# A change to a kernel

A Trainium2 kernel in Tile for eight cores. Each change is traced through the code before it is run; then its result is given, and at the end why.

## The inputs

From the reference program:

~~~python
D_MODEL = 2048
BATCH = 1
SEQ = 256
DEPTH = 1
CHUNK = 64
N_META = 16
LEFT_PAD = CHUNK - N_META
Q_BLOCK = 128
MLA_HEADS = 16
Q_LORA = 512
KV_LORA = 512
QK_NOPE = 128
QK_ROPE = 64
V_HEAD = 128
MLA_WIDTH = MLA_HEADS * V_HEAD
MLA_SCALE = (QK_NOPE + QK_ROPE) ** -0.5
RET_HEADS = 8
RET_DK = 256
RET_DV = 256
RET_WIDTH = RET_HEADS * RET_DV
ROPE_BASE = 10000.0
IN_SIZES = (Q_LORA, KV_LORA, QK_ROPE, RET_HEADS * RET_DK, RET_HEADS * RET_DK, RET_WIDTH, RET_WIDTH, D_MODEL, D_MODEL)
IN_WIDTH = sum(IN_SIZES)
N_GROUPS = 4
EXPERTS_PER_GROUP = 8
N_EXPERTS = N_GROUPS * EXPERTS_PER_GROUP
TOP_K = 2
D_FF_EXPERT = 512
MOE_BLOCK = 128
ALPHA = (2.0 * DEPTH) ** 0.25
BETA = (8.0 * DEPTH) ** -0.25
LN_EPS = 1e-5
kernel_name = 'hybrid_mla_retention_hmoe_deepnorm'
_drawn_inputs = setup_float32
def setup_float32(seed: int = 0) -> dict:
    key = jax.random.key(0)
    ks = jax.random.split(key, 24)
    f32 = jnp.float32
    def nrm(k, shape, scale):
        return jax.random.normal(k, shape, f32) * scale
    return {
        'x': nrm(ks[0], (BATCH, SEQ, D_MODEL), 1.0),
        'meta': nrm(ks[1], (N_META, D_MODEL), 1.0),
        'ln_in_g': 1.0 + nrm(ks[2], (D_MODEL,), 0.02),
        'ln_in_b': nrm(ks[3], (D_MODEL,), 0.02),
        'w_in': nrm(ks[4], (DEPTH, D_MODEL, IN_WIDTH), D_MODEL ** -0.5),
        'w_uq': nrm(ks[5], (DEPTH, Q_LORA, MLA_HEADS * (QK_NOPE + QK_ROPE)), Q_LORA ** -0.5),
        'w_ukv': nrm(ks[6], (DEPTH, KV_LORA, MLA_HEADS * (QK_NOPE + V_HEAD)), KV_LORA ** -0.5),
        'cq_g': 1.0 + nrm(ks[7], (DEPTH, Q_LORA), 0.02),
        'ckv_g': 1.0 + nrm(ks[8], (DEPTH, KV_LORA), 0.02),
        'ret_gn_g': 1.0 + nrm(ks[9], (DEPTH, RET_WIDTH), 0.02),
        'w_pa': nrm(ks[10], (DEPTH, MLA_WIDTH, D_MODEL), BETA * MLA_WIDTH ** -0.5),
        'w_pb': nrm(ks[11], (DEPTH, RET_WIDTH, D_MODEL), BETA * RET_WIDTH ** -0.5),
        'w_out': nrm(ks[12], (DEPTH, D_MODEL, D_MODEL), BETA * D_MODEL ** -0.5),
        'ln1_g': 1.0 + nrm(ks[13], (DEPTH, D_MODEL), 0.02),
        'ln1_b': nrm(ks[14], (DEPTH, D_MODEL), 0.02),
        'w_group': nrm(ks[15], (DEPTH, D_MODEL, N_GROUPS), D_MODEL ** -0.5),
        'b_group': nrm(ks[16], (DEPTH, N_GROUPS), 0.01),
        'w_expert': nrm(ks[17], (DEPTH, D_MODEL, N_EXPERTS), D_MODEL ** -0.5),
        'b_expert': nrm(ks[18], (DEPTH, N_EXPERTS), 0.01),
        'w1': nrm(ks[19], (DEPTH, N_EXPERTS, D_MODEL, D_FF_EXPERT), D_MODEL ** -0.5),
        'w3': nrm(ks[20], (DEPTH, N_EXPERTS, D_MODEL, D_FF_EXPERT), D_MODEL ** -0.5),
        'w2': nrm(ks[21], (DEPTH, N_EXPERTS, D_FF_EXPERT, D_MODEL), BETA * D_FF_EXPERT ** -0.5),
        'ln2_g': 1.0 + nrm(ks[22], (DEPTH, D_MODEL), 0.02),
        'ln2_b': nrm(ks[23], (DEPTH, D_MODEL), 0.02),
    }
def setup_float32(seed=0):
    import zlib
    import numpy as np
    out = dict(_drawn_inputs(seed))
    spreads = {}
    factors = {'w_uq': 2.671,
     'cq_g': 8.0,
     'ckv_g': 8.0,
     'ret_gn_g': 32.166,
     'b_expert': 16.603,
     'ln2_g': 22.495,
     'ln2_b': 22.981,
     'b_group': 40.806}
    for name, (base, spread) in spreads.items():
        noise = np.random.default_rng([zlib.crc32(name.encode()), seed]).standard_normal(out[name].shape)
        drawn = base * np.exp(spread * noise) if base else spread * noise
        out[name] = __import__('jax').numpy.asarray(drawn.astype(out[name].dtype))
    for name, factor in factors.items():
        out[name] = (out[name] * factor).astype(out[name].dtype)
    return out
def setup_inputs():
    return {k: jnp.asarray(v).astype(jnp.bfloat16) for k, v in setup_float32(0).items()}
~~~

## The kernel

This version passes the check below. Parts that the changes do not touch are left out, as marked.

~~~python
import numpy as np
import ml_dtypes
import concourse.bass as bass
import concourse.tile as tile
from concourse import mybir
from concourse.kernels.custom_comms.mesh import (
    tile_mesh_allgather_device,
    tile_mesh_alltoall_device,
)
F32 = mybir.dt.float32
BF16 = mybir.dt.bfloat16
H16 = mybir.dt.float16
U32 = mybir.dt.uint32
ALU = mybir.AluOpType
ACT = mybir.ActivationFunctionType
AX = mybir.AxisListType
NC = 8
GROUPS = [list(range(NC))]
D = 2048
KT = 16
NX = 256
NM = 16
NT = NX + NM
EPS = 1e-5
ALPHA = 2.0 ** 0.25
MLA_SCALE = 192.0 ** -0.5
CAP = 64
ARENA = 190 * 1024
DEPTH_Q = 4
PAYF = NT // 2 + 4
O_RQ = 1088
O_RK = O_RQ + 2048
O_RV = O_RK + 2048
O_RG = O_RV + 2048
O_GA = O_RG + 2048
O_GB = O_GA + 2048
def input_shard_spec():
    ax = ("core_a", "core_b", "hbm")
    return {
        "w_uq": (None, None, ax),
        "w_ukv": (None, None, ax),
        "w_pa": (None, None, ax),
        "w_pb": (None, None, ax),
        "w_out": (None, ax, None),
        "ret_gn_g": (None, ax),
        "w1": (None, ax, None, None),
        "w3": (None, ax, None, None),
        "w2": (None, ax, None, None),
    }
def _positions():
    pos = np.zeros(NT)
    pos[:NX] = NM + np.arange(NX)
    pos[NX:] = np.arange(NM)
    return pos
def _rope(dim):
    inv = 10000.0 ** (-np.arange(0, dim, 2, dtype=np.float64) / dim)
    ang = inv[:, None] * _positions()[None, :]
    return np.cos(ang), np.sin(ang)
def _consts():
# ... lines 60 to 66 left out
    e["ident"] = np.ascontiguousarray(np.eye(128).astype(np.float16)).view(np.float32)
    selk = np.zeros((24, 6, 128))
    for i in range(6):
        for p in range(128):
            selk[i * 4 + p % 4, i, p] = 1
    selk = selk.reshape(24, -1)
    cb, sb = _rope(256)
    f["cosb"], f["sinb"] = cb, sb
    ca, sa = _rope(64)
    f["cosa"] = np.concatenate([ca] * 4, 0)
# ... lines 77 to 83 left out
    for t in range(2):
        for j in range(2):
            mneg[j, t, :] = np.where(tok_chunk > 2 * t + j, -1e30, 0.0)
    bf["mneg"] = mneg.reshape(2, -1)
    pa = np.zeros((128, 128))
# ... lines 89 to 93 left out
    hf["perma"], hf["permb"] = pa, pb
    hf["upper"] = np.triu(np.ones((128, 128)), 1) - 4096.0 * np.eye(128)
    band = np.zeros((128, 135))
    for p in range(128):
        band[p, 7 + 8 * (p % 16)] = 1
    hf["band"] = band
    f["iota"] = np.broadcast_to(np.arange(CAP) - 4096.0, (128, CAP))
    f["io32"] = np.broadcast_to(np.arange(32), (128, 32))
    f["grp32"] = np.broadcast_to(np.arange(32) // 8, (128, 32))
    hm = np.zeros((128, 2))
    for p in range(128):
        hm[p, (p // 32) % 2] = 1
    f["hmask"] = hm
    dec = np.zeros((8, 128, 3, NX))
    n = np.arange(NX)
    for h in range(8):
        g = 1.0 - 2.0 ** (-5.0 - h)
        for t in range(2):
            m = t * 128 + np.arange(128)
            d = n[None, :] - m[:, None]
            dec[h, :, t, :] = np.where(d >= 0, g ** np.maximum(d, 0), 0.0) / 16.0
        m = np.arange(NM)
        dec[h, :NM, 2, :] = g ** (16 + n[None, :] - m[:, None]) / 16.0
    return bf, hf, f, e, selk, dec.reshape(8, 128, 3 * NX)
def _pack(parts, dt):
    offs, cols, o = {}, [], 0
    for k, v in parts.items():
        offs[k] = (o, v.shape[1])
        cols.append(v)
        o += v.shape[1]
    return offs, np.ascontiguousarray(np.concatenate(cols, 1).astype(dt))
PLACED = {
    "selk": (0, 6, 1536), "lnr": (0, 6, 1024), "cfl": (0, 9, 4872), "dec": (0, 3, 3072), "wr": (0, 8, 1280), "cb": (0, 5, 1344), "ch": (0, 17, 1038), "est": (0, 17, 768),
    "wre": (0, 0, 1024), "wrg": (0, 0, 128), "ones": (0, 9, 256),
    "lnv0": (0, 1, 1024), "lnv1": (0, 1, 1024), "lnv2": (6, 8, 1024), "lnv3": (6, 8, 1024), "lnv4": (6, 17, 1024), "lnv5": (6, 17, 1024),
    "xo": (0, 0, 1024), "xm": (0, 0, 1024), "l0h": (0, 0, 1024), "lmh": (0, 0, 1024), "l0hr": (0, 1, 1024), "lmhr": (0, 3, 512),
    "l0t1": (0, 1, 2048), "lmt1": (0, 0, 2048), "l1t1": (8, 9, 2048), "l2t1": (17, 17, 2048), "sqj": (0, 17, 1024),
    "hall": (0, 6, 8192), "payf": (1, 2, 560), "csq": (1, 1, 1088), "callf": (0, 4, 4480), "h0": (1, 8, 2048),
    "sd": (3, 3, 1536), "kvt": (4, 6, 3072), "qn": (4, 5, 1024), "qrh": (4, 5, 1024), "kn": (5, 5, 1088), "krw": (2, 2, 544), "kro": (2, 5, 544),
    "rot_rq": (2, 3, 1024), "rot_rk": (2, 3, 1088), "rvT": (2, 3, 1088), "rv": (2, 3, 1536), "gT": (3, 4, 2048), "wrp": (3, 4, 2048), "oT": (3, 6, 2048),
    "qr": (4, 5, 512), "prb0": (5, 6, 1088), "prb1": (5, 6, 1088), "gate_ga": (5, 6, 1024), "gate_gb": (6, 6, 1024), "m_pb": (6, 7, 2048), "m_pa": (6, 7, 2048),
    "pT0": (6, 6, 1536), "pT1": (6, 6, 1536), "mT": (6, 7, 1024), "oall1": (3, 6, 8192), "oall0": (4, 6, 8192),
    "part": (7, 8, 8192), "recv": (6, 8, 8192), "l1r": (8, 8, 2048), "h1b": (8, 9, 1024), "h1all": (7, 16, 8192), "hr": (8, 8, 1024), "h1": (8, 17, 2048),
    "P": (9, 9, 1024), "PW": (9, 9, 1024), "xT": (9, 14, 8192), "PWT": (9, 16, 1024), "Y": (12, 16, 8192), "part2": (15, 17, 8192), "recv2": (14, 17, 8192),
    "l2r": (17, 17, 2048), "yo": (17, 17, 1024), "yall0": (16, 17, 4096), "yall1": (16, 17, 4096),
    "w_c": (0, 2, 8192), "w_rq": (0, 2, 8192), "w_rk": (0, 2, 8192), "w_rv": (0, 2, 8192), "w_rg": (0, 3, 8192), "w_lat": (0, 4, 8192), "w_ga": (0, 5, 8192), "w_gb": (0, 6, 8192),
    "w_pb": (0, 6, 8192), "w_pa": (0, 6, 8192), "w_o": (0, 7, 8192),
}
LAST = 17
FIRST_EXPERT_STAGE = 3
class Plan:
    def __init__(self, size):
        self.size, self.placed = size, {}
    def find(self, n, p0, p1):
        busy = sorted((o, o + m) for o, m, q0, q1 in self.placed.values() if q0 <= p1 and p0 <= q1)
        at = 0
        for lo, hi in busy:
            if lo - at >= n:
                break
            at = max(at, hi)
        return at if at + n <= self.size else None
    def add(self, name, n, p0, p1):
        n = -(-n // 32) * 32
        at = self.find(n, p0, p1)
        assert at is not None, f"no room for {name}"
        self.placed[name] = (at, n, p0, p1)
    def add_early(self, name, n, p0, p1):
        for p in range(p0, p1 + 1):
            if self.find(n, p, p1) is not None:
                self.add(name, n, p, p1)
                return p
        raise AssertionError(f"no room for {name}")
def kernel(tc, ins, outs):
    nc = tc.nc
    out = outs[0]
    pid = nc.sync.partition_id()
    cbf, chf, cf, ce, cselk, cdec = _consts()
    obf, abf = _pack(cbf, ml_dtypes.bfloat16)
    ohf, ahf = _pack(chf, np.float16)
    of, af = _pack(cf, np.float32)
    oe, ae = _pack(ce, np.float32)
    d_e = nc.inline_tensor(ae, "cst_e")
    d_sk = nc.inline_tensor(np.ascontiguousarray(cselk.astype(ml_dtypes.bfloat16)), "cst_sk")
    d_oh = nc.inline_tensor(np.ascontiguousarray(np.eye(8).astype(ml_dtypes.bfloat16)), "cst_oh")
    d_bf = nc.inline_tensor(abf, "cst_bf")
    d_hf = nc.inline_tensor(ahf, "cst_hf")
    d_f = nc.inline_tensor(af, "cst_f")
    d_dec = nc.inline_tensor(np.ascontiguousarray(cdec.astype(np.float32)), "cst_dec")
    with (
        tc.sbuf_pool(name="const", bufs=1) as cp,
        tc.sbuf_pool(name="act", bufs=1) as ap,
        tc.sbuf_pool(name="tmp", bufs=2) as tp,
        tc.sbuf_pool(name="tq", bufs=6) as tq,
        tc.sbuf_pool(name="arena", bufs=1) as ar,
        tc.psum_pool(name="ps", bufs=8) as pp,
    ):
        _n = [0]
        def psum(dt=F32):
            _n[0] += 1
            return pp.tile([128, 2048 // (4 if dt == F32 else 2)], dt, name=f"ps{_n[0]}", tag="ps")
        plan = Plan(ARENA)
        for nm, (p0, p1, n) in sorted(PLACED.items(), key=lambda kv: -kv[1][2]):
            plan.add(nm, n, p0, p1)
        order = []
        for pr_ in range(2):
            for e in (2 * pr_, 2 * pr_ + 1):
                order += [(f"w{x}_{e}_{half}", 10 + e + pr_) for half in range(2) for x in (1, 3)]
            order += [(f"w2_{e}_{half}", 12 + 3 * pr_) for e in (2 * pr_, 2 * pr_ + 1) for half in range(2)]
        loads, stage = {}, FIRST_EXPERT_STAGE
        for nm, last in order:
            stage = plan.add_early(nm, 8192, stage, last)
            loads.setdefault(stage, []).append(nm)
        def A(shape, dt, name):
            if name not in plan.placed:
                return ap.tile(shape, dt, name=name)
            return ar.tile(shape, dt, name=name, offset=plan.placed[name][0])
        wexp = {}
        def start_stage(p):
            for nm in loads.get(p, ()):
                x, e, half = nm[1], int(nm[3]), int(nm[5])
                t = A([128, 4096], BF16, nm)
                if x == "2":
                    v = t[:].rearrange("p (f c) -> p f c", f=4)
                    wload(v, ins["w2"][0, e, :, half * 1024:(half + 1) * 1024].rearrange("(f p) c -> p f c", p=128))
                else:
                    v = t[:].rearrange("p (k c) -> p k c", k=KT)
                    wload(v, ins["w" + x][0, e, :, half * 256:(half + 1) * 256].rearrange("(k p) c -> p k c", p=128))
                wexp[nm] = v
        _e = [0]
        def evac(out_ap, in_ap):
            _e[0] += 1
            if _e[0] % 2:
                nc.vector.tensor_copy(out_ap, in_ap)
            else:
                nc.scalar.copy(out_ap, in_ap)
        issued = []
        gate = []
        def wdma(out_ap, in_ap):
            i = nc.sync.dma_start(out=out_ap, in_=in_ap)
            if len(issued) >= DEPTH_Q:
                tc.add_manual_dep(
                    i.ins, issued[-DEPTH_Q].ins.name,
                    mybir.DependencyInfo(mybir.DependencyClass.Sync, mybir.DependencyReason.DATA))
            while gate:
                tc.add_manual_dep(
                    i.ins, gate.pop().ins.name,
                    mybir.DependencyInfo(mybir.DependencyClass.Sync, mybir.DependencyReason.DATA))
            issued.append(i)
        def wload(t3, src):
            n = t3.shape[1]
            if n >= 4:
                for q in range(4):
                    sl = slice(q * n // 4, (q + 1) * n // 4)
                    wdma(t3[:, sl], src[:, sl])
            else:
                m = t3.shape[2] // 2
                for j in range(n):
                    for q in range(2):
                        sl = slice(q * m, (q + 1) * m)
                        wdma(t3[:, j, sl], src[:, j, sl])
        est = A([128, ae.shape[1]], F32, "est")
        blkm = est[:, oe["blk"][0]:oe["blk"][0] + 128]
        ident = est[:, oe["ident"][0]:oe["ident"][0] + 64].bitcast(H16)
        selk = A([24, 6, 128], BF16, "selk")
        lnr = A([24, 512], BF16, "lnr")
        lnames = ("ln_in_g", "ln_in_b", "ln1_g", "ln1_b", "ln2_g", "ln2_b")
        def lnload(eng, i):
            nm = lnames[i]
            v = ins[nm][:] if nm.startswith("ln_in") else ins[nm][0, :]
            eng.dma_start(out=lnr[i * 4:(i + 1) * 4], in_=v.rearrange("(c n) -> c n", c=4))
        lnload(nc.scalar, 0)
        lnload(nc.scalar, 1)
        nc.scalar.dma_start(out=selk[:].rearrange("p i m -> p (i m)"), in_=d_sk[:, :])
        xo = A([128, 512], BF16, "xo")
        nc.sync.dma_start(out=xo[:], in_=ins["x"][0, bass.ds(pid * 32, 32), :].rearrange("i (c n) -> (i c) n", c=4))
        nc.sync.dma_start(out=est[:], in_=d_e[:, :])
        w_in = ins["w_in"]
        def win_cols(off, n):
            return w_in[0, :, bass.ds(off, n)].rearrange("(k p) c -> p k c", p=128)
        wc = A([128, 4096], BF16, "w_c")
        wc3 = wc[:].rearrange("p (k c) -> p k c", k=KT)
        wdma(wc3[:, :, 0:128], win_cols(pid * 128, 128))
        xm = A([64, 512], BF16, "xm")
        nc.sync.dma_start(out=xm[:], in_=ins["meta"][:, :].rearrange("i (c n) -> (i c) n", c=4))
        wmain = {}
        def load_main(nm, src):
            t = A([128, 4096], BF16, "w_" + nm)
            t3 = t[:].rearrange("p (k c) -> p k c", k=KT)
            wload(t3, src)
            wmain[nm] = t3
        def CB(k):
            if k == "ident":
                return ident
            if k in ohf:
                o, n = ohf[k]
                return ch[:, o:o + n]
            o, n = obf[k]
            return cb[:, o:o + n]
        def CF(k):
            o, n = of[k]
            return cfl[:, o:o + n]
        nhalf = A([128, 1], F32, "nh")
        nc.vector.memset(nhalf[:], -0.5)
        onef = A([128, 1], F32, "onef")
        nc.vector.memset(onef[:], 1.0)
        oneb = A([1, 32], BF16, "oneb")
        nc.vector.memset(oneb[:], 1.0)
        ones = A([128, 128], H16, "ones")
        nc.vector.memset(ones[:], 1.0)
        def rsqrt(ap_, n=1):
            nc.gpsimd.tensor_tensor(ap_, ap_, nhalf[0:ap_.shape[0], 0:1].broadcast_to([ap_.shape[0], n]), op=ALU.pow)
        epsr = A([1, 4], F32, "epsr")
        nc.vector.memset(epsr[:], 0.0)
# ... lines 307 to 311 left out
        def spread(i):
            p = psum()
            rows = 8 if i < 2 else 24
            nc.tensor.matmul(p[:], selk[0:rows, i, :], lnr[0:rows], start=True, stop=True)
            tl = A([128, 512], BF16, f"lnv{i}")
            nc.scalar.copy(tl[:], p[:])
            lnv.append(tl)
# ... lines 319 to 330 left out
            return t1, rs
        spread(0)
        spread(1)
        sqj = A([128, 512], H16, "sqj")
        def ln_in(src, n, nm):
            s2 = A([128, 2], F32, nm + "s2")
            nc.vector.tensor_reduce(s2[0:n, 0:1], src, axis=AX.X, op=ALU.add)
            nc.scalar.activation(sqj[0:n], src, ACT.Square, accum_out=s2[0:n, 1:2])
            t1, rs = ln_tail(src, s2[0:n], n, nm, lnv[0][0:n], 0)
            h16 = A([128, 512], H16, nm + "h")
            nc.vector.scalar_tensor_tensor(h16[0:n], t1[0:n], rs[0:n, 0:1], lnv[1][0:n], op0=ALU.mult, op1=ALU.add)
            hr = A([128, 4 * n], H16, nm + "hr")
            hr4 = hr[:].rearrange("p (j c i) -> p j i c", j=4, c=4)
            for b in range(2):
                pt = psum(H16)
                for j in range(2):
                    nc.tensor.transpose(pt[:, j * n:(j + 1) * n], h16[0:n, (2 * b + j) * 128:(2 * b + j + 1) * 128], ident[0:n, 0:n])
                pt4 = pt[:, 0:2 * n].rearrange("p (j i c) -> p j i c", j=2, c=4)
                ev = (nc.scalar.copy if b else nc.vector.tensor_copy)(hr4[:, 2 * b:2 * b + 2], pt4)
            return t1, rs, hr, ev
        t1_0, rs_0, hr0, ev0 = ln_in(xo[:], 128, "l0")
        hallt = A([128, NC, 512], H16, "hall")
        tile_mesh_allgather_device(tc, hallt[:], hr0[:], "R p f -> S p R f", replica_groups=GROUPS)
        gate.append(ev0)
        load_main("rq", win_cols(pid * 256 + O_RQ, 256))
        wdma(wc3[:, :, 128:192], w_in[0, :, 1024:1088].rearrange("(k p) c -> p k c", p=128))
        load_main("rk", win_cols(pid * 256 + O_RK, 256))
        vec8 = A([8, 128], BF16, "vec8")
        nc.sync.dma_start(out=vec8[0:4], in_=ins["cq_g"][0, :].rearrange("(k p) -> k p", p=128))
        nc.sync.dma_start(out=vec8[4:8], in_=ins["ckv_g"][0, :].rearrange("(k p) -> k p", p=128))
        oh = A([8, 1], BF16, "oh")
        nc.sync.dma_start(out=oh[:], in_=d_oh[bass.ds(pid, 1), :].rearrange("o p -> p o"))
        cfl = A([128, af.shape[1]], F32, "cfl")
        nc.sync.dma_start(out=cfl[:], in_=d_f[:, :])
        ch = A([128, ahf.shape[1]], H16, "ch")
        nc.sync.dma_start(out=ch[:], in_=d_hf[:, :])
        cb = A([2, abf.shape[1]], BF16, "cb")
        nc.sync.dma_start(out=cb[:], in_=d_bf[:, :])
        dec = A([128, 3, NX], F32, "dec")
        nc.sync.dma_start(out=dec[:].rearrange("p t n -> p (t n)"), in_=d_dec[bass.ds(pid, 1), :, :].rearrange("o p n -> p (o n)"))
        gnr = A([2, 128], BF16, "gnr")
        nc.sync.dma_start(out=gnr[:], in_=ins["ret_gn_g"][0, :].rearrange("(j p) -> j p", j=2))
        load_main("rv", win_cols(pid * 256 + O_RV, 256))
        load_main("rg", win_cols(pid * 256 + O_RG, 256))
        wlat = A([128, 4096], BF16, "w_lat")
        wuq = wlat[:, 0:1536].rearrange("p (s c) -> p s c", s=4)
        wukv = wlat[:, 1536:3584].rearrange("p (s c) -> p s c", s=4)
        wdma(wuq, ins["w_uq"][0].rearrange("(s p) c -> p s c", p=128))
        wdma(wukv, ins["w_ukv"][0].rearrange("(s p) c -> p s c", p=128))
        load_main("ga", win_cols(pid * 256 + O_GA, 256))
        load_main("gb", win_cols(pid * 256 + O_GB, 256))
        for nm in ("pb", "pa"):
            load_main(nm, ins["w_" + nm][0].rearrange("(k p) c -> p k c", p=128))
        wo = A([128, 4096], BF16, "w_o")
        wo3 = wo[:].rearrange("p (j c) -> p j c", j=2)
        wload(wo3, ins["w_out"][0].rearrange("(j p) c -> p j c", p=128))
        wr = A([128, 4, 4, 40], BF16, "wr")
        nc.vector.memset(wr[:], 0.0)
        for i in range(2, 6):
            lnload(nc.sync, i)
        wrg = A([128, 4, 4, 4], BF16, "wrg")
        nc.sync.dma_start(out=wrg[:], in_=ins["w_group"][0].rearrange("(c p j) e -> p c j e", c=4, j=4))
        wre = A([128, 4, 4, 32], BF16, "wre")
        nc.sync.dma_start(out=wre[:], in_=ins["w_expert"][0].rearrange("(c p j) e -> p c j e", c=4, j=4))
        nc.gpsimd.tensor_copy(wr[:, :, :, 0:4], wrg[:])
        nc.gpsimd.tensor_copy(wr[:, :, :, 8:40], wre[:])
        rb = A([1, 40], BF16, "rb")
        nc.vector.memset(rb[:], -1e30)
        nc.sync.dma_start(out=rb[:, 0:4], in_=ins["b_group"][0:1, :])
        nc.sync.dma_start(out=rb[:, 8:40], in_=ins["b_expert"][0:1, :])
        _, _, hm, _ = ln_in(xm[:], 64, "lm")
        hv = hallt[:].rearrange("p r (j c i) -> p r j c i", j=4, c=4)
        hmv = hm[:].rearrange("p (j c i) -> p j c i", j=4, c=4)
        def hx(k):
            c, j = divmod(k, 4)
            return hv[:, :, j, c, :]
        def o3(p_ap):
            return p_ap.rearrange("p (r i) -> p r i", r=8)
        def projT(w3, c0, m, meta):
            px = psum()
            for k in range(KT):
                nc.tensor.matmul(o3(px[0:m, 0:NX]), w3[:, k, c0:c0 + m], hx(k), start=k == 0, stop=k == KT - 1)
            if not meta:
                return px, None
            pm = psum()
            for k in range(KT):
                nc.tensor.matmul(pm[0:m, 0:NM], w3[:, k, c0:c0 + m], hmv[:, k % 4, k // 4, :], start=k == 0, stop=k == KT - 1)
            return px, pm
        start_stage(1)
        pg_ = psum()
        nc.tensor.matmul(pg_[:, 0:1], vec8[:], oh[:], start=True, stop=True)
        gsl = A([128, 1], F32, "gsl")
        nc.vector.tensor_copy(gsl[:], pg_[:, 0:1])
        px, pm = projT(wc3, 0, 128, True)
        payf = A([128, PAYF], F32, "payf")
        pay = payf[:, 0:NT // 2].bitcast(H16)
        csq = A([128, NT], F32, "csq")
# ... lines 428 to 444 left out
        def rope_key():
            px, pm = projT(wc3, 128, 64, True)
            krw = A([64, NT], H16, "krw")
            nc.scalar.copy(krw[:, 0:NX], px[0:64, 0:NX])
            nc.scalar.copy(krw[:, NX:NT], pm[0:64, 0:NM])
            krA, krB = psum(), psum()
            nc.tensor.matmul(krA[:, 0:NT], CB("perma")[0:64], krw[:], start=True, stop=True)
            nc.tensor.matmul(krB[:, 0:NT], CB("permb")[0:64], krw[:], start=True, stop=True)
            kro = A([128, NT], H16, "kro")
            rope_mix(kro[:], krA[:, 0:NT], krB[:, 0:NT], CF("cosa"), CF("sina"), NT)
            return kro
        def rope_mix(dst, A, B, cos, sin, n):
            t1 = tq.tile([128, NT], F32, name="rt1", tag="t")
            t2 = tq.tile([128, NT], F32, name="rt2", tag="t")
            nc.vector.tensor_tensor(t1[:, :n], A, cos, op=ALU.mult)
            nc.vector.tensor_tensor(t2[:, :n], B, sin, op=ALU.mult)
            nc.vector.tensor_tensor(dst, t1[:, :n], t2[:, :n], op=ALU.add)
        rot = {}
        for nm, n in (("rq", NX), ("rk", NT)):
            r = A([128, 2, n], H16, "rot_" + nm)
            ph = [projT(wmain[nm], half * 128, 128, n == NT) for half in range(2)]
            for i, lo, w in ((0, 0, NX), (1, NX, NM)):
                if lo >= n:
                    continue
                a0, a1 = ph[0][i][:, 0:w], ph[1][i][:, 0:w]
                cs, sn = CF("cosb")[:, lo:lo + w], CF("sinb")[:, lo:lo + w]
                tt = [tq.tile([128, NT], F32, name=f"q{j}", tag="t") for j in range(4)]
                nc.vector.tensor_tensor(tt[0][:, :w], a0, cs, op=ALU.mult)
                nc.vector.tensor_tensor(tt[1][:, :w], a0, sn, op=ALU.mult)
                nc.vector.tensor_tensor(tt[2][:, :w], a1, sn, op=ALU.mult)
                nc.vector.tensor_tensor(tt[3][:, :w], a1, cs, op=ALU.mult)
                nc.vector.tensor_tensor(r[:, 0, lo:lo + w], tt[0][:, :w], tt[2][:, :w], op=ALU.subtract)
                nc.vector.tensor_tensor(r[:, 1, lo:lo + w], tt[3][:, :w], tt[1][:, :w], op=ALU.add)
            rot[nm] = r
        kro = rope_key()
        rvT = A([128, 2, NT], H16, "rvT")
        for half in range(2):
            px, pm = projT(wmain["rv"], half * 128, 128, True)
            nc.scalar.copy(rvT[:, half, 0:NX], px[:, 0:NX])
            nc.vector.tensor_copy(rvT[:, half, NX:NT], pm[:, 0:NM])
        start_stage(3)
        sd = A([128, 3, NX], H16, "sd")
        for t, n, q0 in ((0, 128, 0), (1, 128, 128), (2, NM, 0)):
            pS = psum()
            for half in range(2):
                nc.tensor.matmul(pS[:n, q0:NX], rot["rk"][:, half, t * 128:t * 128 + n], rot["rq"][:, half, q0:NX], start=half == 0, stop=half == 1)
            nc.vector.tensor_tensor(sd[:n, t, q0:NX], pS[:n, q0:NX], dec[:n, t, q0:NX], op=ALU.mult)
        rv = A([128, 3, 256], H16, "rv")
        for t, n in ((0, 128), (1, 128), (2, NM)):
            pv = psum(H16)
            for half in range(2):
                nc.tensor.transpose(pv[:n, half * 128:(half + 1) * 128], rvT[:, half, t * 128:t * 128 + n], ident)
            nc.scalar.copy(rv[:n, t, :], pv[:n, 0:256])
        pgn = psum()
        nc.tensor.matmul(pgn[:, 0:2], gnr[:], ident[0:2, 0:2], start=True, stop=True)
        gng = A([128, 2], F32, "gng")
        nc.vector.tensor_scalar(gng[:], pgn[:, 0:2], 0.5, None, op0=ALU.mult)
        gT = A([128, 2, NX], F32, "gT")
        for half in range(2):
            px, _ = projT(wmain["rg"], half * 128, 128, False)
            th = tq.tile([128, NX], F32, name="gth", tag="t")
            nc.scalar.activation(th[:], px[:, 0:NX], ACT.Tanh, scale=0.5)
            nc.vector.scalar_tensor_tensor(th[:], th[:], 1.0, px[:, 0:NX], op0=ALU.add, op1=ALU.mult)
# ... lines 508 to 510 left out
        for blk in range(4):
            x1 = w4[:, :, :, 128:160]
            x2 = w4[:, :, :, 160:192]
            src = (x1, x2, x2, x1)[blk]
            nc.gpsimd.tensor_copy(wrp[:, :, blk * 64:(blk + 1) * 64].rearrange("p s (h c) -> p s h c", h=2), src)
        oT = A([128, 2, 2, NX], H16, "oT")
        obs = []
        for t in range(2):
# ... lines 519 to 522 left out
            st = tp.tile([128, 6], F32, name="gst", tag="gst")
            mv = tp.tile([128, 2], F32, name="gmv", tag="gmv")
            nc.vector.bn_stats(st[:], po[:, 0:256])
            nc.vector.bn_aggr(mv[:], st[:])
            rs = tp.tile([128, 1], F32, name="grs", tag="grs")
            nc.vector.tensor_scalar(rs[:], mv[:, 1:2], EPS, None, op0=ALU.add)
            rsqrt(rs[:])
            ob = tp.tile([128, 256], H16, name="ob", tag="ob")
# ... lines 531 to 556 left out
        for ps_, o in ((pA, 0), (pB, 128)):
            for s in range(4):
                nc.tensor.matmul(ps_[:, 0:NX], wrp[:, s, o:o + 128], call[:, s, 0:NX], start=s == 0, stop=s == 3)
        qr = A([128, NX], H16, "qr")
        rope_mix(qr[:], pA[:, 0:NX], pB[:, 0:NX], CF("cosa")[:, 0:NX], CF("sina")[:, 0:NX], NX)
        qrh = A([128, 2, NX], H16, "qrh")
        for h in range(2):
            nc.vector.tensor_scalar(qrh[:, h, :], qr[:], CF("hmask")[:, h:h + 1], None, op0=ALU.mult)
        pbT = psum(H16)
        for t in range(2):
# ... lines 567 to 580 left out
        for h in range(2):
            for t in range(2):
# ... lines 583 to 587 left out
                mx = tp.tile([128, 1], F32, name="mx", tag="mx")
                nc.vector.tensor_reduce(mx[:], pS[:, 0:NT], axis=AX.X, op=ALU.max, negate=True)
                nb = tp.tile([128, 1], F32, name="nb", tag="nb")
                nc.vector.tensor_tensor(nb[:], mx[:], r5[:, t:t + 1], op=ALU.mult)
                pr = tq.tile([128, NT], F32, name="pr", tag="t")
                sm = tp.tile([128, 1], F32, name="sm", tag="sm")
                nc.scalar.activation(pr[:], pS[:, 0:NT], ACT.Exp, bias=nb[:, 0:1], scale=r5[:, t:t + 1], accum_out=sm[:])
                ri = tp.tile([128, 1], F32, name="ri", tag="ri")
                nc.vector.reciprocal(ri[:], sm[:])
                if t == 0:
                    prbt = A([128, 2, NT], H16, f"prb{h}")
                prb = prbt[:, t, :]
                nc.vector.tensor_scalar(prb, pr[:], ri[:, 0:1], None, op0=ALU.mult)
                prbs[h, t] = prb
        gt = {}
        def merge_gate(nm):
            g = A([128, 2, NX], H16, "gate_" + nm)
            for j in range(2):
                pg, _ = projT(wmain[nm], j * 128, 128, False)
                nc.scalar.activation(g[:, j, :], pg[:, 0:NX], ACT.Tanh, scale=0.5)
            gt[nm] = g
        def merge_proj(b, nm, gn):
            m = A([128, 2, NX], F32, "m_" + nm)
            o4 = oall[b][:].rearrange("p r (j n) -> p (r j) n", j=2)
            for j in range(2):
                pm = psum()
                for k in range(KT):
                    nc.tensor.matmul(pm[:, 0:NX], wmain[nm][:, k, j * 128:(j + 1) * 128], o4[:, k, :], start=k == 0, stop=k == KT - 1)
                nc.vector.scalar_tensor_tensor(m[:, j, :], gt[gn][:, j, :], 1.0, pm[:, 0:NX], op0=ALU.add, op1=ALU.mult)
            return m
        merge_gate("ga")
        start_stage(6)
        pT = {}
        for h in range(2):
            pT[h] = A([128, 3, NX], H16, f"pT{h}")
            pPT = psum(H16)
            for t in range(2):
                for kt, n, o in ((0, 128, t * 128), (1, 128, 256), (2, NM, 384 + t * 128)):
                    if kt == 1 and t == 0:
                        continue
                    nc.tensor.transpose(pPT[:n, o:o + 128], prbs[h, t][:, kt * 128:kt * 128 + n], ident)
            nc.vector.tensor_copy(pT[h][:, 0, :], pPT[:, 0:256])
            nc.scalar.copy(pT[h][:, 1, 128:NX], pPT[:, 256:384])
            nc.scalar.copy(pT[h][:NM, 2, :], pPT[:NM, 384:640])
        for h in range(2):
            po = psum()
            vs = slice(h * 256 + 128, h * 256 + 256)
            nc.tensor.matmul(po[:, 0:NX], kvt[:, 0, vs], pT[h][:, 0, :], start=True, stop=False)
            nc.tensor.matmul(po[:, 0:NX], kvt[:NM, 2, vs], pT[h][:NM, 2, :], start=False, stop=False)
            nc.tensor.matmul(po[:, 128:NX], kvt[:, 1, vs], pT[h][:, 1, 128:NX], start=False, stop=True)
            evac(oT[:, 0, h, :], po[:, 0:NX])
        tile_mesh_allgather_device(tc, oall[0][:], oT[:, 0].rearrange("p j n -> p (j n)"), "R p f -> S p R f", replica_groups=GROUPS)
        merge_gate("gb")
        mb = merge_proj(1, "pb", "gb")
        for i in range(2, 6):
            spread(i)
        ma = merge_proj(0, "pa", "ga")
        mT = A([128, 2, NX], H16, "mT")
        for j in range(2):
            nc.vector.tensor_tensor(mT[:, j, :], ma[:, j, :], mb[:, j, :], op=ALU.add)
        start_stage(7)
        part = A([128, 4096], H16, "part")
        recv = A([128, 4096], H16, "recv")
        for t in range(2):
            for c in range(4):
                p = psum()
                for j in range(2):
                    nc.tensor.matmul(p[:], mT[:, j, t::2], wo3[:, j, c * 512:(c + 1) * 512], start=j == 0, stop=j == 1)
                evac(part[:, (t * 4 + c) * 512:(t * 4 + c + 1) * 512], p[:])
            tile_mesh_alltoall_device(tc, recv[:, t * D:(t + 1) * D], part[:, t * D:(t + 1) * D], "R (S a) f -> S (R a) f", replica_groups=GROUPS)
        start_stage(8)
        def fold(src, order):
            p = psum()
            for i, u in enumerate(order):
                nc.tensor.matmul(p[:], CB("band")[:, 7 - u:135 - u], src[:, i * 512:(i + 1) * 512], start=i == 0, stop=i == 7)
            return p
        def ln_res(pf, sc, res, nm, g, b, dst):
            r = A([128, 512], F32, nm + "r")
            s2 = A([128, 2], F32, nm + "s2")
            nc.vector.scalar_tensor_tensor(r[:], pf[:], sc, res, op0=ALU.mult, op1=ALU.add, accum_out=s2[:, 0:1])
            nc.scalar.activation(sqj[:], r[:], ACT.Square, accum_out=s2[:, 1:2])
            t1, rs = ln_tail(r[:], s2[:], 128, nm, g, 2)
            if dst is not None:
                nc.vector.scalar_tensor_tensor(dst, t1[:], rs[:, 0:1], b, op0=ALU.mult, op1=ALU.add)
            return t1, rs
# ... lines 673 to 686 left out
        T = 32
        pl, plb = psum(), psum()
        n = 0
        for j in range(4):
            for c in range(4):
                lhs = hr[:, j, c * 32:(c + 1) * 32]
                nc.tensor.matmul(plb[0:T, 0:40], lhs, wr[:, c, j, :], start=n == 0, stop=False)
                nc.tensor.matmul(pl[0:T, 0:40], lhs, wr[:, c, j, :], start=n == 0, stop=n == 15)
                n += 1
        nc.tensor.matmul(plb[0:T, 0:40], oneb[:], rb[:], start=False, stop=True)
        g8 = A([T, 8], F32, "g8")
        gi = A([T, 8], U32, "gi")
        nc.vector.max(g8[:], plb[0:T, 0:8])
        nc.vector.max_index(gi[:], g8[:], plb[0:T, 0:8])
        gf = A([T, 1], F32, "gf")
        nc.vector.tensor_copy(gf[:], gi[:, 0:1])
        eb = A([T, 32], F32, "eb")
        nc.vector.tensor_scalar(eb[:], CF("grp32")[:T], gf[:, 0:1], -1e30, op0=ALU.not_equal, op1=ALU.mult)
        nc.vector.tensor_tensor(eb[:], eb[:], plb[0:T, 8:40], op=ALU.add)
        e8 = A([T, 8], F32, "e8")
        ei = A([T, 8], U32, "ei")
        nc.vector.max(e8[:], eb[:])
        nc.vector.max_index(ei[:], e8[:], eb[:])
        ef = A([T, 2], F32, "ef")
# ... lines 711 to 720 left out
        gm = A([T, 1], F32, "gm")
        nc.vector.tensor_reduce(gm[:], pl[0:T, 0:4], axis=AX.X, op=ALU.max, negate=True)
        ge = A([T, 4], F32, "ge")
        gsum = A([T, 1], F32, "gsum")
# ... lines 725 to 734 left out
        G = A([T, 32], F32, "G")
# ... lines 736 to 743 left out
        nc.tensor.matmul(pP[:, 0:8], CB("upper"), Mkb[:], start=True, stop=False)
        nc.tensor.matmul(pP[:, 4:8], ones[:], Mkb[:, 0:4], start=False, stop=True)
        P = A([128, 8, CAP], H16, "P")
        PW = A([128, 8, CAP], H16, "PW")
# ... lines 748 to 760 left out
        PWT = A([128, 2, 2, 128], H16, "PWT")
# ... lines 762 to 767 left out
        Y = A([128, 2, D], H16, "Y")
        part2 = A([128, 2, 2, 2, 512], H16, "part2")
        recv2 = A([128, 4096], H16, "recv2")
        def up(e, hh):
            for half in range(2):
                pa_, pb_ = psum(), psum()
                for x, p in ((1, pa_), (3, pb_)):
                    tv = wexp[f"w{x}_{e}_{half}"]
                    for f in range(2):
                        for k in range(KT):
                            nc.tensor.matmul(p[:, f * CAP:(f + 1) * CAP], tv[:, k, f * 128:(f + 1) * 128], xT[:, k, e * CAP:(e + 1) * CAP], start=k == 0, stop=k == KT - 1)
                th = tq.tile([128, 2 * CAP], F32, name="eth", tag="t")
                nc.scalar.activation(th[:], pa_[:, 0:2 * CAP], ACT.Tanh, scale=0.5)
                nc.vector.scalar_tensor_tensor(th[:], th[:], 1.0, pa_[:, 0:2 * CAP], op0=ALU.add, op1=ALU.mult)
                nc.vector.tensor_tensor(hh[:, half * 2:half * 2 + 2, :].rearrange("p f s -> p (f s)"), th[:], pb_[:, 0:2 * CAP], op=ALU.mult)
        def down(pr_, hs, c):
            py = psum()
            for f in range(4):
                for ee in range(2):
                    w = wexp[f"w2_{pr_ * 2 + ee}_{c // 2}"]
                    nc.tensor.matmul(py[ee * 64:(ee + 1) * 64, :], hs[ee][:, f, :], w[:, f, (c % 2) * 512:(c % 2 + 1) * 512], start=f == 0, stop=f == 3)
            evac(Y[:, pr_, c * 512:(c + 1) * 512], py[:])
        def combine(c):
            for t in range(2):
                p = psum()
                for pr_ in range(2):
                    nc.tensor.matmul(p[:], PWT[:, pr_, t, :], Y[:, pr_, c * 512:(c + 1) * 512], start=pr_ == 0, stop=pr_ == 1)
                evac(part2[:, c // 2, t, c % 2, :], p[:])
        def send(half):
            tile_mesh_alltoall_device(
                tc, recv2[:, half * 2048:(half + 1) * 2048], part2[:, half].rearrange("p t c n -> p (t c n)"),
                "R (S a) f -> S (R a) f", replica_groups=GROUPS)
        for pr_ in range(2):
            hs = []
            for ee in range(2):
                e = pr_ * 2 + ee
                start_stage(10 + e + pr_)
                hh = tp.tile([128, 4, CAP], H16, name="hh", tag=f"hh{ee}")
# ... lines 806 to 826 left out
        for h in range(2):
# ... lines 828 to 830 left out
            tile_mesh_allgather_device(tc, yall[:], yo[:, cs], "R (a u) n -> S (R a) (u n)", sizes={"u": 8, "a": 16}, replica_groups=GROUPS)
            (nc.scalar if h else nc.sync).dma_start(out=o2[:, :, h, :], in_=yall[:].rearrange("p (u n) -> p u n", u=8))
~~~

## The check

Each version is built for the chip and then run in the instruction-level simulator with its race detector on. The run must end, and the outputs must be finite and agree with the reference within bounds. A version can fail by a data race, a semaphore race, a deadlock, NaN or inf, wrong values, a read of memory that it has not written, or a refusal by the build. The simulator fills memory that was never written with NaN and refuses most reads of bytes that still belong to an earlier tile. Tile gives a tile its slot at its first write; tiles of one tag take their slots in the order in which the code first writes them, while other ready work may be reordered; a deadlock over slots is found when the kernel is built.

## Change 1, to the kernel above

~~~diff
--- before.py
+++ after.py
@@ -25,7 +25,7 @@
 ALPHA = 2.0 ** 0.25
 MLA_SCALE = 192.0 ** -0.5
 CAP = 64
-ARENA = 190 * 1024
+ARENA = 36 * 1024 + 512 + 20 * 8192
 DEPTH_Q = 4
 PAYF = NT // 2 + 4
 O_RQ = 1088
@@ -123,30 +123,30 @@
         o += v.shape[1]
     return offs, np.ascontiguousarray(np.concatenate(cols, 1).astype(dt))
 PLACED = {
-    "selk": (0, 6, 1536), "lnr": (0, 6, 1024), "cfl": (0, 9, 4872), "dec": (0, 3, 3072), "wr": (0, 8, 1280), "cb": (0, 5, 1344), "ch": (0, 17, 1038), "est": (0, 17, 768),
-    "wre": (0, 0, 1024), "wrg": (0, 0, 128), "ones": (0, 9, 256),
-    "lnv0": (0, 1, 1024), "lnv1": (0, 1, 1024), "lnv2": (6, 8, 1024), "lnv3": (6, 8, 1024), "lnv4": (6, 17, 1024), "lnv5": (6, 17, 1024),
+    "selk": (0, 6.3, 1536), "lnr": (0, 6.3, 1024), "cfl": (0, 9, 4872), "dec": (0, 3, 3072), "wr": (6, 8, 1280), "cb": (0, 5, 1344), "ch": (0, 17, 1038), "est": (0, 17, 768),
+    "wre": (6, 6, 1024), "wrg": (6, 6, 128), "ones": (0, 9, 256),
+    "lnv0": (0, 1, 1024), "lnv1": (0, 1, 1024), "lnv2": (6.3, 8, 1024), "lnv3": (6.3, 8, 1024), "lnv4": (6.3, 17, 1024), "lnv5": (6.3, 17, 1024),
     "xo": (0, 0, 1024), "xm": (0, 0, 1024), "l0h": (0, 0, 1024), "lmh": (0, 0, 1024), "l0hr": (0, 1, 1024), "lmhr": (0, 3, 512),
     "l0t1": (0, 1, 2048), "lmt1": (0, 0, 2048), "l1t1": (8, 9, 2048), "l2t1": (17, 17, 2048), "sqj": (0, 17, 1024),
     "hall": (0, 6, 8192), "payf": (1, 2, 560), "csq": (1, 1, 1088), "callf": (0, 4, 4480), "h0": (1, 8, 2048),
     "sd": (3, 3, 1536), "kvt": (4, 6, 3072), "qn": (4, 5, 1024), "qrh": (4, 5, 1024), "kn": (5, 5, 1088), "krw": (2, 2, 544), "kro": (2, 5, 544),
     "rot_rq": (2, 3, 1024), "rot_rk": (2, 3, 1088), "rvT": (2, 3, 1088), "rv": (2, 3, 1536), "gT": (3, 4, 2048), "wrp": (3, 4, 2048), "oT": (3, 6, 2048),
-    "qr": (4, 5, 512), "prb0": (5, 6, 1088), "prb1": (5, 6, 1088), "gate_ga": (5, 6, 1024), "gate_gb": (6, 6, 1024), "m_pb": (6, 7, 2048), "m_pa": (6, 7, 2048),
-    "pT0": (6, 6, 1536), "pT1": (6, 6, 1536), "mT": (6, 7, 1024), "oall1": (3, 6, 8192), "oall0": (4, 6, 8192),
+    "qr": (4, 5, 512), "prb0": (5, 6, 1088), "prb1": (5, 6, 1088), "gate_ga": (5, 6.6, 1024), "gate_gb": (6, 6.3, 1024), "m_pb": (6.3, 7, 2048), "m_pa": (6.6, 7, 2048),
+    "pT0": (6, 6, 1536), "pT1": (6, 6, 1536), "mT": (6.6, 7, 1024), "oall1": (3, 6.3, 8192), "oall0": (4, 6.6, 8192),
     "part": (7, 8, 8192), "recv": (6, 8, 8192), "l1r": (8, 8, 2048), "h1b": (8, 9, 1024), "h1all": (7, 16, 8192), "hr": (8, 8, 1024), "h1": (8, 17, 2048),
     "P": (9, 9, 1024), "PW": (9, 9, 1024), "xT": (9, 14, 8192), "PWT": (9, 16, 1024), "Y": (12, 16, 8192), "part2": (15, 17, 8192), "recv2": (14, 17, 8192),
     "l2r": (17, 17, 2048), "yo": (17, 17, 1024), "yall0": (16, 17, 4096), "yall1": (16, 17, 4096),
-    "w_c": (0, 2, 8192), "w_rq": (0, 2, 8192), "w_rk": (0, 2, 8192), "w_rv": (0, 2, 8192), "w_rg": (0, 3, 8192), "w_lat": (0, 4, 8192), "w_ga": (0, 5, 8192), "w_gb": (0, 6, 8192),
-    "w_pb": (0, 6, 8192), "w_pa": (0, 6, 8192), "w_o": (0, 7, 8192),
+    "w_c": (0, 2.1, 8192), "w_rq": (0, 2, 8192), "w_rk": (0, 2.1, 8192), "w_rv": (0, 2.2, 8192), "w_rg": (0, 3, 8192), "w_lat": (0, 4, 8192), "w_ga": (0, 5, 8192), "w_gb": (0, 6, 8192),
+    "w_pb": (0, 6.3, 8192), "w_pa": (0, 6.6, 8192), "w_o": (0, 7, 8192),
 }
-LAST = 17
-FIRST_EXPERT_STAGE = 3
+FIRST_EXPERT_STAGE = 2.2
+STAGES = [0, 1, 2, 2.1, 2.2, 3, 4, 5, 6, 6.3, 6.6, 7, 8, 9, 10, 11, 12, 13, 14, 15, 16, 17]
 class Plan:
     def __init__(self, size):
-        self.size, self.placed = size, {}
+        self.size, self.placed, self.base = size, {}, 0
     def find(self, n, p0, p1):
-        busy = sorted((o, o + m) for o, m, q0, q1 in self.placed.values() if q0 <= p1 and p0 <= q1)
-        at = 0
+        busy = sorted((o, o + m) for o, m, q0, q1 in self.placed.values() if q0 <= p1 and p0 <= q1 and o + m > self.base)
+        at = self.base
         for lo, hi in busy:
             if lo - at >= n:
                 break
@@ -157,8 +157,10 @@
         at = self.find(n, p0, p1)
         assert at is not None, f"no room for {name}"
         self.placed[name] = (at, n, p0, p1)
+    def close_small(self):
+        self.base = max(o + m for o, m, _, _ in self.placed.values())
     def add_early(self, name, n, p0, p1):
-        for p in range(p0, p1 + 1):
+        for p in [q for q in STAGES if p0 <= q <= p1]:
             if self.find(n, p, p1) is not None:
                 self.add(name, n, p, p1)
                 return p
@@ -192,7 +194,9 @@
             _n[0] += 1
             return pp.tile([128, 2048 // (4 if dt == F32 else 2)], dt, name=f"ps{_n[0]}", tag="ps")
         plan = Plan(ARENA)
-        for nm, (p0, p1, n) in sorted(PLACED.items(), key=lambda kv: -kv[1][2]):
+        for nm, (p0, p1, n) in sorted(PLACED.items(), key=lambda kv: (kv[1][2] >= 8192, kv[1][0] - kv[1][1], -kv[1][2])):
+            if n >= 8192 and not plan.base:
+                plan.close_small()
             plan.add(nm, n, p0, p1)
         order = []
         for pr_ in range(2):
@@ -275,6 +279,11 @@
         wdma(wc3[:, :, 0:128], win_cols(pid * 128, 128))
         xm = A([64, 512], BF16, "xm")
         nc.sync.dma_start(out=xm[:], in_=ins["meta"][:, :].rearrange("i (c n) -> (i c) n", c=4))
+        vec8 = A([8, 128], BF16, "vec8")
+        nc.sync.dma_start(out=vec8[0:4], in_=ins["cq_g"][0, :].rearrange("(k p) -> k p", p=128))
+        nc.sync.dma_start(out=vec8[4:8], in_=ins["ckv_g"][0, :].rearrange("(k p) -> k p", p=128))
+        oh = A([8, 1], BF16, "oh")
+        nc.sync.dma_start(out=oh[:], in_=d_oh[bass.ds(pid, 1), :].rearrange("o p -> p o"))
         wmain = {}
         def load_main(nm, src):
             t = A([128, 4096], BF16, "w_" + nm)
@@ -355,11 +364,6 @@
         load_main("rq", win_cols(pid * 256 + O_RQ, 256))
         wdma(wc3[:, :, 128:192], w_in[0, :, 1024:1088].rearrange("(k p) c -> p k c", p=128))
         load_main("rk", win_cols(pid * 256 + O_RK, 256))
-        vec8 = A([8, 128], BF16, "vec8")
-        nc.sync.dma_start(out=vec8[0:4], in_=ins["cq_g"][0, :].rearrange("(k p) -> k p", p=128))
-        nc.sync.dma_start(out=vec8[4:8], in_=ins["ckv_g"][0, :].rearrange("(k p) -> k p", p=128))
-        oh = A([8, 1], BF16, "oh")
-        nc.sync.dma_start(out=oh[:], in_=d_oh[bass.ds(pid, 1), :].rearrange("o p -> p o"))
         cfl = A([128, af.shape[1]], F32, "cfl")
         nc.sync.dma_start(out=cfl[:], in_=d_f[:, :])
         ch = A([128, ahf.shape[1]], H16, "ch")
@@ -384,20 +388,6 @@
         wo = A([128, 4096], BF16, "w_o")
         wo3 = wo[:].rearrange("p (j c) -> p j c", j=2)
         wload(wo3, ins["w_out"][0].rearrange("(j p) c -> p j c", p=128))
-        wr = A([128, 4, 4, 40], BF16, "wr")
-        nc.vector.memset(wr[:], 0.0)
-        for i in range(2, 6):
-            lnload(nc.sync, i)
-        wrg = A([128, 4, 4, 4], BF16, "wrg")
-        nc.sync.dma_start(out=wrg[:], in_=ins["w_group"][0].rearrange("(c p j) e -> p c j e", c=4, j=4))
-        wre = A([128, 4, 4, 32], BF16, "wre")
-        nc.sync.dma_start(out=wre[:], in_=ins["w_expert"][0].rearrange("(c p j) e -> p c j e", c=4, j=4))
-        nc.gpsimd.tensor_copy(wr[:, :, :, 0:4], wrg[:])
-        nc.gpsimd.tensor_copy(wr[:, :, :, 8:40], wre[:])
-        rb = A([1, 40], BF16, "rb")
-        nc.vector.memset(rb[:], -1e30)
-        nc.sync.dma_start(out=rb[:, 0:4], in_=ins["b_group"][0:1, :])
-        nc.sync.dma_start(out=rb[:, 8:40], in_=ins["b_expert"][0:1, :])
         _, _, hm, _ = ln_in(xm[:], 64, "lm")
         hv = hallt[:].rearrange("p r (j c i) -> p r j c i", j=4, c=4)
         hmv = hm[:].rearrange("p (j c i) -> p j c i", j=4, c=4)
@@ -477,6 +467,7 @@
                 nc.vector.tensor_tensor(r[:, 1, lo:lo + w], tt[3][:, :w], tt[1][:, :w], op=ALU.add)
             rot[nm] = r
         kro = rope_key()
+        start_stage(2.2)
         rvT = A([128, 2, NT], H16, "rvT")
         for half in range(2):
             px, pm = projT(wmain["rv"], half * 128, 128, True)
@@ -617,6 +608,20 @@
             return m
         merge_gate("ga")
         start_stage(6)
+        wr = A([128, 4, 4, 40], BF16, "wr")
+        nc.vector.memset(wr[:], 0.0)
+        for i in range(2, 6):
+            lnload(nc.sync, i)
+        wrg = A([128, 4, 4, 4], BF16, "wrg")
+        nc.sync.dma_start(out=wrg[:], in_=ins["w_group"][0].rearrange("(c p j) e -> p c j e", c=4, j=4))
+        wre = A([128, 4, 4, 32], BF16, "wre")
+        nc.sync.dma_start(out=wre[:], in_=ins["w_expert"][0].rearrange("(c p j) e -> p c j e", c=4, j=4))
+        nc.gpsimd.tensor_copy(wr[:, :, :, 0:4], wrg[:])
+        nc.gpsimd.tensor_copy(wr[:, :, :, 8:40], wre[:])
+        rb = A([1, 40], BF16, "rb")
+        nc.vector.memset(rb[:], -1e30)
+        nc.sync.dma_start(out=rb[:, 0:4], in_=ins["b_group"][0:1, :])
+        nc.sync.dma_start(out=rb[:, 8:40], in_=ins["b_expert"][0:1, :])
         pT = {}
         for h in range(2):
             pT[h] = A([128, 3, NX], H16, f"pT{h}")
@@ -638,9 +643,11 @@
             evac(oT[:, 0, h, :], po[:, 0:NX])
         tile_mesh_allgather_device(tc, oall[0][:], oT[:, 0].rearrange("p j n -> p (j n)"), "R p f -> S p R f", replica_groups=GROUPS)
         merge_gate("gb")
+        start_stage(6.3)
         mb = merge_proj(1, "pb", "gb")
         for i in range(2, 6):
             spread(i)
+        start_stage(6.6)
         ma = merge_proj(0, "pa", "ga")
         mT = A([128, 2, NX], H16, "mT")
         for j in range(2):
~~~

### Trace

1. The hunks in order.
- `ARENA` grows from 190 * 1024 = 194560 to 36864 + 512 + 163840 = 201216 bytes per partition.
- `PLACED` gets fractional stages. `wr`, `wre`, `wrg` start at 6; `selk`, `lnr` end at 6.3; `lnv2..5` start at 6.3; `w_c`, `w_rk` end at 2.1, `w_rv` at 2.2, `w_pb` at 6.3, `w_pa` at 6.6.
- `FIRST_EXPERT_STAGE` becomes 2.2, and `STAGES` replaces the integer range.
- `Plan` gains `base` and `close_small`; small tiles are placed first, 8192-byte ones above them.
- The `vec8` and `oh` loads move before the first allgather.
- The router weights, `rb` and `lnload(nc.sync, i)` move after `start_stage(6)`.
- `start_stage(2.2)`, `(6.3)` and `(6.6)` are added.

2. Does the sort leave `base` unset for a large tile? The key begins with `kv[1][2] >= 8192`, so False sorts first. The first large tile meets `not plan.base` and calls `close_small`. `find` then starts at `self.base` and drops intervals ending at or below it. The method is consistent.

3. Does the small region fit?
- Stage 0: 1536+1024+4896+3072+1344+1056+768+256+2048 = 16000. Five 1024 tiles make 21120, then 512+2048+2048+1024+4480 give 31232.
- Stage 3: the long-lived tiles total 19968, `h0` makes 22016, and 1536+1024+1088+1088+1536+2048+2048+2048+544 = 12960 more give 34976.
- Stage 6: 12608 + 14848 = 27456.

The largest sum found is 34976, under 37376. Holes may push `base` higher, but `find` is bounded only by `self.size`, so a higher base costs slabs and causes no immediate refusal.

4. Are there enough slabs? At stage 0, `hall` and eleven weights take 12 of about 20. At stage 6 the fixed ones are `hall`, `oall1`, `oall0`, `recv`, `w_gb`, `w_pb`, `w_pa`, `w_o`, eight in all. At stage 10, `h1all` and `xT` leave about 18, and the 24 expert tiles have staggered ends from 10 to 15. `add_early` may use any stage up to the last. No shortage shows.

5. Is each early expert load behind the reads of what it replaces? At 2.2 the reusable slabs are those ending at 2 or 2.1: `w_rq`, `w_rk`, `w_c`. The last reader of `w_c` is `projT(wc3, 128, 64, True)` in `rope_key`, and `kro = rope_key()` stands directly above `start_stage(2.2)`. `w_rv` ends at 2.2 and is read by the `rvT` loop before `start_stage(3)`. `loads.get(p)` matches because the same literal 2.2 is used.

6. Stages 6.3 and 6.6 follow the same test. `hall` and `w_gb` end at 6, and `merge_gate("gb")` precedes `start_stage(6.3)`. `w_pb`, `oall1`, `gate_gb`, `selk` and `lnr` are last read by `merge_proj(1, "pb", "gb")` and the four `spread` calls, before `start_stage(6.6)`. `w_pa`, `oall0` and `gate_ga` are read by `merge_proj(0, ...)` before `start_stage(7)`. `m_pa` and `mT` are first written after 6.6 begins. Each replaced tile has its last printed access earlier in program order, so no slot cycle appears.

7. Are the moved reads still fed? `spread(i)` for i in 2..5 reads rows 0:24 of `lnr`. Rows 0:8 come from the scalar-queue loads and rows 8:24 from the moved loads at stage 6, before the spreads. `spread(0)` and `spread(1)` read only `lnr[0:8]`. `wr` is memset, then columns 0:4 and 8:40 are copied from `wrg` and `wre`; the router matmuls read it at stage 8. `rb` is memset and loaded before its matmul. GpSimd touches only SBUF here, as required. These close.

8. Do `vec8` and `oh` have their sources? `d_oh` and `pid` are defined at the top, and both tiles are complete before `nc.tensor.matmul(pg_[:, 0:1], vec8[:], oh[:]...)`. This closes.

9. Does the larger arena still share SBUF with the other pools? The Trainium skill, on SBUF, gives 224 KiB active less 16 KiB of descriptor scratch, about 208 KiB. Counting the arena at its full `ARENA`, about 212,800 − 201216 = about 11,600 would remain.
- `tq`: six buffers of `[128, NT]` F32, 6 × 1088 = 6528. Left: about 5,100.
- `tp`, two buffers: `ob` 512, `hh0` and `hh1` 512 each, and seven 32-byte slots (`gst`, `gmv`, `grs`, `mx`, `nb`, `sm`, `ri`). That is 2 × 1760 = 3520. Left: about 1,600.
- `ap`, names absent from `PLACED`, padded to 32: `nh` 32, `onef` 32, `oneb` 64, `epsr` 32, four `s2` 128, `vec8` 256, `oh` 32, `gnr` 256, `rb` 96, `gsl` 32, `gng` 32 make 992. `g8`, `gi`, `gf`, `e8`, `ei`, `ef` at 32 and `eb` at 128 add 320. `gm`, `ge`, `gsum` add 96 and `G` 128. Total 1536. Left: under 100.

10. Does anything else need those few bytes? `r5` and `Mkb` are read in printed lines, are absent from `PLACED`, and are created in lines left out; at least 64 bytes if they are pool tiles. `ln_tail` returns an `rs` for each of four calls, up to 128 more, though its body is partly left out and may reuse `s2`. The router's omitted lines between `ef` and `Mkb` must also hold weights and one-hot masks; a `[T, 32]` F32 mask costs 128. With the old `ARENA` counted in full, about 6,700 bytes remained after the same list, so the old version had room for all of this and the new one, if its pool takes all of `ARENA`, has nearly none.

11. Could the `vec8` move change a race? Its loads join the sync queue before the gated weight loads. They write fresh tiles that nothing else overlaps, so no new hazard arises.

12. Weighing. The riskiest reordered accesses, the slab reuse at 2.2, 6.3 and 6.6, close by the placement of the `start_stage` calls. The open place is total SBUF space. With `ARENA` counted in full, the printed tiles alone come close to about 208 KiB, and tiles used but created in omitted lines likely exceed that. The exact limit and those sizes are not certain. The likeliest failure is a refusal for space at build, before any run; otherwise the version should pass.

Verdict before the run: the build refuses it (chance of passing: 45 in 100).

### Result

The version passed the check.

## Why change 1 passed

A near version deadlocked:

~~~text
concourse.bass_interp.DeadlockException: Deadlock detected!
Tile callf_329 (needed by I-331, InstRemoteDMABroadcastHostgenTriggerAnt from custom_comms/mesh.py::135) is waiting for a slot of tag 'offset=15168 bytes=4480 bufs=1 align_bytes=32' of pool 'arena' (bufs=1); live tiles on the bytes of that tag's free slots: wr_247.
Tile wrp_720 (needed by I-721, InstTensorCopy from kernel.py::510) is waiting for a slot of tag 'offset=26816 bytes=2048 bufs=1 align_bytes=32' of pool 'arena' (bufs=1); live tiles on the bytes of that tag's free slots: payf_316.
[cut]
~~~

From that version to this one:

~~~diff
--- before.py
+++ after.py
@@ -389,8 +389,4 @@
         wo3 = wo[:].rearrange("p (j c) -> p j c", j=2)
         wload(wo3, ins["w_out"][0].rearrange("(j p) c -> p j c", p=128))
-        wr = A([128, 4, 4, 40], BF16, "wr")
-        nc.vector.memset(wr[:], 0.0)
-        for i in range(2, 6):
-            lnload(nc.sync, i)
         _, _, hm, _ = ln_in(xm[:], 64, "lm")
         hv = hallt[:].rearrange("p r (j c i) -> p r j c i", j=4, c=4)
@@ -613,4 +609,8 @@
         merge_gate("ga")
         start_stage(6)
+        wr = A([128, 4, 4, 40], BF16, "wr")
+        nc.vector.memset(wr[:], 0.0)
+        for i in range(2, 6):
+            lnload(nc.sync, i)
         wrg = A([128, 4, 4, 4], BF16, "wrg")
         nc.sync.dma_start(out=wrg[:], in_=ins["w_group"][0].rearrange("(c p j) e -> p c j e", c=4, j=4))
~~~

The easiest break was a tile written before the stage from which the plan grants its bytes. The plan lists `"wr": (6, 8, 1280)`, so those bytes may be shared with tiles that end before 6, such as `"callf": (0, 4, 4480)`. What keeps this right is that `wr = A([128, 4, 4, 40], BF16, "wr")` and `nc.vector.memset(wr[:], 0.0)` stand after `start_stage(6)`.

The near version kept both lines before `ln_in(xm[:], 64, "lm")`. The deciding rule is the check's own: a tile takes its slot at its first write. The early memset therefore took bytes inside the range at `offset=15168 bytes=4480`. The message says `callf_329` waits with `wr_247` live there.

`wr` is freed only after the router matmuls that read `wr[:, c, j, :]`. They come after the attention work that very likely needs `callf`, so the wait closes on itself. The second line, `wrp_720` waiting on `payf_316`, is likely the same stall: `payf` stays live because the stuck broadcast, likely its reader, cannot run.

In the kernel before the change the early memset was safe because `wr` was planned as `(0, 8, 1280)`.

On a chip. No chip run of this version is shown, and a pass in the simulator leaves that open.

The trace in hindsight. Steps 10 and 12 went wrong. Step 12 says "tiles used but created in omitted lines likely exceed that". Step 9's printed sum, recounted, stays within about 208 KiB with little spare. Guessed sizes for unseen tiles were then weighed as a refusal, against a limit the Trainium skill's SBUF page gives only as about 208 KiB. The printed lines show no overflow, and the pass shows that everything fitted; which assumption was off is not shown.

The real risk was half visited. Step 7 asks whether `wr` is fed, and step 6 concludes "no slot cycle appears" from tiles that do not include `wr`. Neither sets the first write of `wr` against its new start stage 6. Comparing `"wr": (6, 8, 1280)` with `start_stage(6)` above the memset would have shown why that hunk had to move with the plan.

To carry over. When a hand-made arena plan delays a tile's start stage, check that its first write, a memset included, also moves behind the last use of every tile that ends before that stage and whose bytes it may now share.
